# A change to a kernel

A Trainium2 kernel in raw Bass. Each change is traced through the code before it is run; then its result is given, and at the end why.

## The inputs

From the reference program:

~~~python
D_MODEL = 1024
BATCH = 1
SEQ = 256
DEPTH = 2
HEAD_DIM = 64
MIX_HALF = D_MODEL // 2
SGU_GROUPS = 4
SGU_WIDTH = MIX_HALF
SGU_GROUP_DIM = SGU_WIDTH // SGU_GROUPS
CHUNK = 128
DIFF_HEADS = MIX_HALF // (2 * HEAD_DIM)
DIFF_QK = DIFF_HEADS * 2 * HEAD_DIM
DIFF_V = DIFF_HEADS * 2 * HEAD_DIM
Q_BLOCK = 128
DIL_PAIRS = ((128, 1), (512, 4), (2048, 16))
DIL_GROUPS = len(DIL_PAIRS)
DIL_HEADS = MIX_HALF // HEAD_DIM
DIL_WIDTH = DIL_HEADS * HEAD_DIM
WIN_BLOCK = 128
CONV_WIDTH = MIX_HALF
CONV_K = 31
EVEN_IN = 2 * SGU_WIDTH + 2 * DIFF_QK + DIFF_V
ODD_IN = 2 * DIL_GROUPS * DIL_WIDTH + DIL_WIDTH + 2 * CONV_WIDTH
MIX_OUT = SGU_WIDTH + DIFF_V
N_EVEN = (DEPTH + 1) // 2
N_ODD = DEPTH // 2
N_EXPERTS = 16
N_EXPERT_GROUPS = 4
EXPERTS_PER_GROUP = N_EXPERTS // N_EXPERT_GROUPS
TOP_K = 2
EXPERT_FF = D_MODEL // 2
RMS_EPS = 1e-6
LN_EPS = 1e-5
kernel_name = 'hybrid_sgu_diffattn_dilated_conformer_moe'
~~~

The reference program's inputs, by name, type and shape:

~~~text
x: float32 [1, 256, 1024]
c: float32 [1, 1024]
norm1_g: float32 [2, 1024]
norm2_g: float32 [2, 1024]
ada_w: float32 [2, 1024, 6144]
ada_b: float32 [2, 6144]
ev_w_in: float32 [1, 1024, 2560]
ev_w_out: float32 [1, 1024, 1024]
sgu_ln_g: float32 [1, 512]
sgu_ln_b: float32 [1, 512]
sgu_w: float32 [1, 4, 128, 128]
sgu_b: float32 [1, 4, 128]
lam_q1: float32 [1, 64]
lam_k1: float32 [1, 64]
lam_q2: float32 [1, 64]
lam_k2: float32 [1, 64]
diff_subln_g: float32 [1, 128]
od_w_in: float32 [1, 1024, 4608]
od_w_out: float32 [1, 1024, 1024]
conv_w: float32 [1, 31, 512]
conv_b: float32 [1, 512]
conv_ln_g: float32 [1, 512]
conv_ln_b: float32 [1, 512]
router_w: float32 [1024, 16]
router_b: float32 [16]
moe_w_gu: float32 [2, 16, 1024, 1024]
moe_w_down: float32 [2, 16, 512, 1024]
final_g: float32 [1024]
~~~

## The kernel

This version passes the check below. Parts that the changes do not touch are left out, as marked.

~~~python
from contextlib import ExitStack
import concourse.bass as bass
from concourse import mybir
ALU = mybir.AluOpType
ACT = mybir.ActivationFunctionType
AX = mybir.AxisListType.X
F32 = mybir.dt.float32
F32R = mybir.dt.float32r
I32 = mybir.dt.int32
P = 128
D = 1024
KC = D // P
T = 2
PANELS = 7
POS = 16
SLOTS = 64
W = 512
# ... lines 18 to 21 left out
C_C, C_NG, C_ADAB, C_CONVB, C_CLG, C_CLB = 0, 8, 40, 136, 140, 144
C_CONVW = 148
C_SGUB = C_CONVW + 4 * TAPS
C_RW = C_SGUB + 4
C_ALL = C_RW + KC * 16
# ... lines 27 to 32 left out
DENSE = 10
# ... lines 34 to 104 left out
        self.slot = at % PANELS
        self.before = at // PANELS
        self.landed = 16 * (self.before + 1)
        self.done = self.before + 1
def pre_place(l, item):
    return Place(PRE_AT[l] + PRE[l].index(item))
# ... lines 111 to 114 left out
def body_place(l, item):
    return Place(BODY_AT[l] + BODY[l].index(item))
# ... lines 117 to 123 left out
NORM_ROOT = [1, 6, 7, 9, 10]
ATT_PE = ["S0 F T0 S2 T1 A0 A1 F T2 S4 T3 A2 A3 F T4 F T5 F A4 A5".split(),
# ... lines 126 to 132 stand in the diff
        h0 = 4 * j if t == 0 else 2 * (j - 2)
        return t, slice(h0, h0 + nh), nh, nk
# ... lines 135 to 138 left out
def trunk(nc, x, cols, rows, router_b, ada_w, ev_w_in, ev_w_out, sgu_w, od_w_in, od_w_out, w_gu, w_down,
          final_g, out):
    ctx = ExitStack()
    with ctx:
        def sb(name, shape, dt=F32):
            return ctx.enter_context(nc.sbuf_tensor(name, shape, dt))
        def sem(name):
            return ctx.enter_context(nc.semaphore(name))
        ring = sb("ring", [P, PANELS, KC * W])
        xs = sb("xs", [P, T, D])
        xh = sb("xh", [P, T, D])
        with nc.sbuf_tensor("hT_r", [P, KC * T * P], F32R) as hT_r:
            pass
        hT = sb("hT", [P, KC, T * P])
        gb = sb("gb", [P, 2, D])
        col = sb("col", [P, C_ALL])
        ident = sb("ident", [P, P])
        ones = sb("ones", [P, P])
# ... lines 157 to 161 left out
        HEAD, TAIL = 7168, 5632
# ... lines 163 to 165 left out
        mod = sb("mod", [P, 2, 48])
        modp = sb("modp", [P, 2, 16])
        table = sb("table", [P, 344])
        order = sb("order", [P, 16], I32)
        rb_row = sb("rb_row", [P, 16])
        with nc.sbuf_tensor("tail", [P, TAIL], F32) as tail:
            pass
        bank = [ctx.enter_context(nc.psum_tensor(f"bank{b}", [P, 512], F32)) for b in range(8)]
# ... lines 174 to 176 left out
        def view(off, *dims, base=scr):
            n = 1
            for d in dims:
                n *= d
            if base is scr and off >= HEAD:
                base, off = tail, off - HEAD
            v = base[:, off:off + n]
            if len(dims) == 2:
                v = v.rearrange("p (a b) -> p a b", a=dims[0])
            if len(dims) == 3:
                v = v.rearrange("p (a b c) -> p a b c", a=dims[0], b=dims[1])
            if len(dims) == 4:
                v = v.rearrange("p (a b c d) -> p a b c d", a=dims[0], b=dims[1], c=dims[2])
            return v
        sm = lambda off, *dims: view(off, *dims, base=small)
        cact = sm(0, 8)
        ssq, rms_t, rstd = sm(8, 2), sm(10, 2), sm(12, 2)
        shift = lambda l, s, c: mod[:, l, 24 * s + c:24 * s + c + 1]
        scale = lambda l, s, c: mod[:, l, 24 * s + 8 + c:24 * s + 9 + c]
        xshift = lambda l, c: modp[:, l, c:c + 1]
        xscale = lambda l, c: modp[:, l, 8 + c:9 + c]
        def fours(a):
            return a.rearrange("p (q c) -> p c q", c=4)
        def chunks4(a):
            return a.rearrange("p (c q) -> p c q", c=4)
# ... lines 202 to 219 left out
        lg = sm(424, 2, 16)
# ... lines 221 to 232 left out
        one2 = [sm(720 + 2 * k, 2) for k in range(6)]
# ... lines 234 to 247 left out
        qz = [view(0, 4, 256), view(3072, 4, 256)]
        wT, sgw = view(1024, 4, 128), view(3072, 4, 128)
# ... lines 250 to 256 stand in the diff
        glu = view(5120, 4, 286)
        conv = view(7168, 4, 256)
# ... lines 259 to 266 left out
        hT_all = hT[:, :, :].rearrange("p c n -> p (c n)")
        x_hi, x_lo = sb("x_hi", [P, T, D], F32R), sb("x_lo", [P, T, D], F32R)
# ... lines 269 to 286 left out
        room = view(181, 16, base=table)
        rover = view(197, 2, 16, base=table)
# ... lines 289 to 294 stand in the diff
        fgrow = gb[:, 0, :]
        front_done, half_in = sem("front_done"), sem("half_in")
        front_in = [sem("front_in0"), sem("front_in1")]
        panel_in = [sem(f"panel_in{s}") for s in range(PANELS)]
        panel_done = [sem(f"panel_done{s}") for s in range(PANELS)]
# ... lines 300 to 305 left out
        modp_full, modp_out = sem("modp_full"), sem("modp_out")
        acc_out, row_sum, rows_added = (sem(n) for n in ("acc_out", "row_sum", "rows_added"))
        late_out = sem("late_out")
        router_part, router_out, pick_step = (sem(n) for n in ("router_part", "router_out", "pick_step"))
        quarter, xh_dve = sem("quarter"), sem("xh_dve")
        part_ready, acc_ready, half_ready = (sem(n) for n in ("part_ready", "acc_ready", "half_ready"))
        ada_step = sem("ada_step")
        dve_step = sem("dve_step")
# ... lines 314 to 319 stand in the diff
        fill_dve = [sem("fill_dve0"), sem("fill_dve1")]
# ... lines 321 to 328 left out
        class_full, class_out, v_turned, merged, og_turned, out_half = (sem(n) for n in (
# ... lines 330 to 339 left out
        hi_ready, lo_ready = sem("hi_ready"), sem("lo_ready")
# ... lines 341 to 368 left out
        def emptied(l, f):
            mine = FILLS[l][f][1] in DVE_EMPTIES[l]
            n = sum((FILLS[l][g][1] in DVE_EMPTIES[l]) == mine for g in range(f + 1))
            return (fill_dve if mine else fill_act)[l], n
        def wait_fill(eng, l, f):
            pl = pre_place(l, FILLS[l][f][:2])
# ... lines 375 to 380 stand in the diff
            def load(pl, dst, src, wait):
                if wait:
                    sp.wait_ge(panel_done[pl.slot], pl.before)
                sp.dma_start(dst, src).then_inc(panel_in[pl.slot], 16)
# ... lines 385 to 404 left out
            def load_body(l):
                e = {k: k for k in range(NATURAL)}
                for at, (kind, k) in enumerate(BODY[l]):
                    if at == FRONT_AT[l]:
                        sp.wait_ge(turn_free, FRONT_FREE[l])
                        load_front(l, 0, 0)
                    if l == 1 and at == MERGED_AT:
                        sp.wait_ge(merged, 1)
                        for r in range(4):
                            for t in range(T):
# ... lines 415 to 422 stand in the diff
                        load_front(l, 1, e[NATURAL])
                    pl = body_place(l, (kind, k))
# ... lines 425 to 427 left out
                    if k not in e:
                        if k == NATURAL:
                            sp.wait_ge(order_ready, l + 1)
# ... lines 431 to 466 left out
        def _(pool):
# ... lines 468 to 479 left out
            for v in range(8):
                pool.memset(nslope[:, 0, v:v + 1], -(2.0 ** (-2 * (v // 2 + 1))))
                last = pool.memset(nslope[:, 1, v:v + 1], -(2.0 ** -(v + 1)))
# ... lines 483 to 490 left out
            pool.iota(idx, [[-1, 2 * P]], base=P + 256, channel_multiplier=1).then_inc(dist_i, 1)
# ... lines 492 to 497 left out
            pool.affine_select(out=dist[:, 1, :], in_=dist[:, 0, :], compare_op=ALU.is_ge, fill=BIG, base=0,
                               pattern=[[1, 2 * P]], channel_multiplier=-1).then_inc(dist_i, 1)
# ... lines 500 to 505 stand in the diff
                pool.tensor_tensor(to, of, minus_half.to_broadcast([P, of.shape[1]]), ALU.pow).then_inc(pow_done, 1)
            root(0)
# ... lines 508 to 517 left out
            pool.tensor_tensor(router_pick, ident[:, 0:16], ident[:, 32:48], ALU.add).then_inc(pick_step, 1)
            pool.wait_ge(pick_step, 1)
# ... lines 520 to 527 stand in the diff
        @block.tensor
        def _(pe):
            turn, misc = Turn(), Turn()
            def take(which):
                sems = turn_free if which is turn else misc_free
                if which.n:
                    pe.wait_ge(sems, which.value())
            def give(which, ins):
                ins.then_inc(turn_full if which is turn else misc_full, 1)
                which.tick()
            def transposes(blocks, which=None, rows_=P):
                which = which or turn
                b = bank[6] if which is turn else bank[7]
                take(which)
                for k, src in enumerate(blocks):
# ... lines 543 to 577 stand in the diff
                for _ in range(n):
                    pe.matmul(b[:, :], ident[:, :], ident[:, :].unsqueeze(1).to_broadcast([P, 4, P]),
                              start=True, stop=True)
            def ada_sum(acc, pl):
                take(misc)
                pe.wait_ge(panel_done[pl.slot], pl.done)
                ins = column_sums(bank[7], 0, acc, ones[:, 0:1])
                give(misc, ins)
            def column_sums(b, at, acc, one):
                for m in range(4):
                    for g in range(0, P, 32):
# ... lines 589 to 614 stand in the diff
                ins.then_inc(row_sum, 1)
# ... lines 616 to 639 left out
            def fill(l, f, cs=None):
# ... lines 641 to 645 left out
                cs = cs or range(4 * (f % 2), 4 * (f % 2) + 4)
                if f >= 4 and cs[0] == 0:
                    pe.wait_ge(*emptied(l, f - 4))
                    pe.wait_ge(*emptied(l, f - 3))
                x_part, w = (mixT if kind == "out" else hT), panel(pl.slot)
                if f % 2 == 0:
                    pe.wait_ge(panel_in[pl.slot], pl.landed)
                for c in cs:
                    if p == 0 and l == 0 and c < 4:
                        pe.wait_ge(hT_dve, c + 1)
# ... lines 656 to 665 stand in the diff
                                            start=(c == 0), stop=(c == KC - 1), skip_group_check=True)
# ... lines 667 to 671 left out
                if cs[-1] == KC - 1:
                    ins.then_inc(panel_done[pl.slot], 1)
            def attention(l, g, between):
                base = DENSE * l
# ... lines 676 to 770 left out
            def conv_part(j, *cs):
                pl, f = pre_place(1, ("out", j)), 18 + 2 * j
                w = panel(pl.slot)
                if cs[0] == 4:
# ... lines 775 to 778 left out
                    pe.wait_ge(panel_in[pl.slot], pl.landed)
# ... lines 780 to 783 left out
            def attended_T(t):
                pe.wait_ge(cout_ready, t + 1)
# ... lines 786 to 800 stand in the diff
                def late_rows(*js):
# ... lines 802 to 824 left out
                def out_part(j, t, *cs):
                    pl = pre_place(0, ("out", j))
                    pe.wait_ge(panel_in[pl.slot], pl.landed)
                    made = aout_ready if cs[0] < 4 else bout_ready
                    pe.wait_ge(turn_free, mixed[t, made])
                    if cs[0] == 4:
                        pe.wait_ge(*emptied(0, 6 + 2 * j + t))
                        if j == 0:
                            pe.wait_ge(late_out, t + 1)
                    for c in cs:
                        ins = pe.matmul(fill_bank(10 + 2 * j + t, 0)[:, :], mixT[:, c, t * P:(t + 1) * P],
                                        panel(pl.slot)[:, c, :], start=(c == 4), stop=(c == 3), skip_group_check=True)
                    if c == 3:
                        ins.then_inc(*((panel_done[pl.slot], 1) if t else (out_half, 1)))
# ... lines 839 to 867 left out
                out_part(0, 1, 4, 5, 6, 7)
# ... lines 869 to 876 stand in the diff
# ... lines 877 to 929 left out
                pe.wait_ge(*emptied(1, 17))
# ... lines 931 to 964 stand in the diff
                pe.matmul(bank[7][:, 16:32], tri[:, :], oh1[:, 1, :], start=False, stop=True)
                pe.matmul(bank[7][:, 32:48], ones[:, :], oh1[:, 0, :], start=True, stop=False)
# ... lines 967 to 974 stand in the diff
            def gather(b, ccs, slots, w):
                for c, cc in enumerate(ccs):
# ... lines 977 to 982 left out
            def gate_up(b, h, ws, first, last):
                r, done = SLOTS // len(ws), []
# ... lines 985 to 1021 left out
            def experts(l):
# ... lines 1023 to 1068 left out
                def result(b):
# ... lines 1070 to 1078 left out
                    done = down(to, actT[b % 2], ws, ccs)
# ... lines 1080 to 1098 left out
                def residual_in(k):
# ... lines 1100 to 1107 stand in the diff
                        over = pe.value_load(flag[0:1, l:l + 1])
# ... lines 1109 to 1161 left out
            for n in (0, 1):
                ada_row(n)
                keep_busy(1)
# ... lines 1165 to 1177 stand in the diff
        @block.scalar
        def _(act):
            turn = Turn()
            def turn_copy(dst, n):
                act.wait_ge(turn_full, turn.value(1))
                turn.tick()
                act.activation(dst, n, ACT.Copy).then_inc(turn_free, 1)
            def square(ph, k):
                t, j = (k % 2, k // 2) if ph % 2 else (k // 2, k % 2)
                to = view(2048 + W * k, W) if ph % 2 else xh[:, t, j * W:(j + 1) * W]
                of = xs[:, t, j * W:(j + 1) * W] if ph in (0, 1, 3) else bank[4 + k][:, :]
                return act.activation(to, of, ACT.Square, accum_out=ssq4[:, t, j:j + 1])
# ... lines 1190 to 1229 stand in the diff
                t, hs, nh, nk = att_fill(l, j)
# ... lines 1231 to 1236 left out
            def attention(l, g, between):
                base = DENSE * l
# ... lines 1239 to 1335 left out
            def odd():
# ... lines 1337 to 1356 left out
                for c in range(4):
                    act.activation(mixT[:, 4 + c, :], conv[:, c, :], ACT.Silu, scale=col[:, C_CLG + c:C_CLG + c + 1],
                                   bias=col[:, C_CLB + c:C_CLB + c + 1]).then_inc(dout_ready, 1)
# ... lines 1360 to 1364 left out
            def row_out(n):
                l, a = ROUTE_ROWS[n]
                pl = body_place(l, ("A", a))
# ... lines 1368 to 1380 stand in the diff
                    act.wait_ge(*((h_full, h_at(l, "H", g, n)) if k == 2 else (t_full, t_at(l, "H", g, n))))
                    w = width(g)
                    for c, cc in enumerate(chunks(g, n)):
                        ins = act.activation(hg_of[g][:, cc, 0:w], bank[k][:, c * w:(c + 1) * w], ACT.Identity,
                                             scale=xscale(l, cc), bias=xshift(l, cc))
                    ins.then_inc(y_free if k == 2 else t_free, 1)
                def turn_out(kind, n, dst, w):
                    act.wait_ge(t_full, t_at(l, kind, n))
                    act.activation(dst.rearrange("p a b -> p (a b)")[:, 0:w], bank[3][:, 0:w], ACT.Copy).then_inc(t_free, 1)
# ... lines 1390 to 1427 left out
            act.dma_start(xs[:, :, :], x.rearrange("(t p) d -> p t d", p=P)).then_inc(x_in, 16)
            act.wait_ge(cols_in, 16)
            act.wait_ge(consts, 4)
            act.activation(cact, col[:, C_C:C_C + 8], ACT.Silu).then_inc(cact_ready, 1)
            squares(0)
            for l in range(2):
                norm(2 * l)
# ... lines 1435 to 1444 stand in the diff
                overflow(l)
            act.wait_ge(pow_done, NORM_ROOT[4])
            act.wait_ge(fg_half, 1)
            act.activation(xh[:, 0, 0:W], xh[:, 0, 0:W], ACT.Copy, scale=rstd[:, 0:1]).then_inc(final_half, 1)
            act.wait_ge(final_half, 1)
            for t in range(T):
                act.wait_ge(final_ready, t + 1)
                act.dma_start(out[t * P:(t + 1) * P, :], xh[:, t, :]).then_inc(out_sem, 16)
            act.wait_ge(out_sem, 32)
        @block.vector
        def _(dve):
            misc = Turn()
            steps = [0]
            def step(ins):
                steps[0] += 1
                ins.then_inc(dve_step, 1)
                dve.wait_ge(dve_step, steps[0])
            def misc_in():
                dve.wait_ge(misc_full, misc.value(1))
                misc.tick()
# ... lines 1465 to 1503 left out
            def open_phase(ph):
                scale_up(ph // 2, ph % 2, range(8)).then_inc(x_ready, 1)
# ... lines 1506 to 1529 left out
            def rstd_of(ph):
                dve.wait_ge(ssq_ready, ph + 1)
                step(dve.tensor_tensor(ssq, ssq4[:, :, 0], ssq4[:, :, 1], ALU.add))
                dve.tensor_scalar(rms_t, ssq, 1.0 / D, RMS_EPS, ALU.mult, ALU.add).then_inc(pow_asked, 1)
            def tile_1(ph):
                dve.wait_ge(pow_done, NORM_ROOT[ph])
                for j in range(2):
# ... lines 1537 to 1565 stand in the diff
                if n >= 2 and (l == 0 or n >= 8):
# ... lines 1567 to 1674 left out
            def residual(l, f, k):
                j, t = k // 2, k % 2
                if t == 0:
                    dve.wait_ge(out_half, 2 * l + j + 1)
# ... lines 1679 to 1690 stand in the diff
                    o = R_LAM + 128 * k
                    step(dve.tensor_tensor(lam_p[:, k, :], row[:, o:o + 64], row[:, o + 64:o + 128], ALU.mult))
                dve.tensor_reduce(lam_t[:, 0:2], lam_p, AX, ALU.add).then_inc(lam_part, 1)
# ... lines 1694 to 1747 left out
                gates_out(0, (1,))
# ... lines 1749 to 1755 stand in the diff
                ada_acc(acc_odd[0], pre_place(1, ("ada", 4)))
                ada_acc(acc_odd[1], pre_place(1, ("ada", 5)))
# ... lines 1758 to 1838 left out
                dense_scores(5)
# ... lines 1840 to 1847 stand in the diff
                    ins = dve.scalar_tensor_tensor(out=tmp[:, t, :], in0=vals[:, t, :], scalar=one[:, t:t + 1],
                                                   in1=rev16[:, 0:width], op0=ALU.is_ge, op1=ALU.mult)
# ... lines 1850 to 1859 stand in the diff
                step(dve.reciprocal(one2[0], one2[0]))
# ... lines 1861 to 1865 left out
                dve.tensor_tensor(pair_sum, q4[:, :, :, 0], q4[:, :, :, 1], ALU.add).then_inc(misc_free, 1)
# ... lines 1867 to 1888 left out
# ... lines 1889 to 1906 stand in the diff
                step(dve.tensor_tensor(rg[:, 2:4, :], gates, one2[3].unsqueeze(2).to_broadcast([P, 2, 16]), ALU.mult))
                dve.tensor_copy(rg[:, 5, :], bank[7][:, 32:48]).then_inc(misc_free, 1)
                dve.wait_ge(misc_free, misc.n)
                dve.tensor_copy(rg[:, 4, :], no16)
# ... lines 1911 to 1916 stand in the diff
                step(dve.tensor_tensor(chosen, fuller.unsqueeze(1).to_broadcast([P, SORTED, SORTED]),
# ... lines 1918 to 1962 left out
                def activation(b):
                    dve.wait_ge(sil_ready, nth(l, b))
                    dve.tensor_tensor(act_t[b % 2], bank[b % 2][:, 256:512], sil[b % 2], ALU.mult).then_inc(act_ready, 1)
# ... lines 1966 to 2072 left out
            scale_up(0, 0, range(4, 8)).then_inc(x_ready, 1)
            dve.wait_ge(turn_full, 1)
# ... lines 2075 to 2082 stand in the diff
            over = experts(0)
            dve.wait_ge(tail_free, 3)
            overflow(0, over)
            tail_rstd(2)
# ... lines 2087 to 2094 stand in the diff
            overflow(1, over)
            tail_rstd(4)
            dve.wait_ge(fg_in, 16)
            dve.tensor_tensor(xh[:, 0, 0:W], bank[4][:, :], fgrow[:, 0:W], ALU.mult).then_inc(fg_half, 1)
            dve.wait_ge(pow_done, NORM_ROOT[4])
# ... lines 2100 to 2135 left out
~~~

## The check

Each version is built for the chip and then run in the instruction-level simulator with its race detector on. The run must end, and the outputs must be finite and agree with the reference within bounds. A version can fail by a data race, a semaphore race, a deadlock, NaN or inf, wrong values, a read of memory that it has not written, or a refusal by the build. The simulator fills memory that was never written with NaN and refuses most reads of bytes that still belong to an earlier tile.

## Change 1, to the kernel above

~~~diff
--- before.py
+++ after.py
@@ -126,7 +126,7 @@
           "S0 F T0 S2 F T1 A0 A1 F T2 S4 T3 A2 A3 F T4 F T5 A4 A5 F".split()]
 ATT_ACT = ["S0 S1 F T0 T1 S2 S3 F T2 T3 S4 S5 F T4 F T5 F".split(),
            "S0 S1 F T0 T1 S2 S3 T2 T3 F S4 S5 F T4 T5".split()]
-QUARTERS = [[0, 1, 2, 3], [0, 2, 1, 3]]
+QUARTERS = range(4)
 def att_fill(l, j):
     nh, nk, t = (4, P, 0) if j < 2 else (2, 2 * P, 1)
     if l == 0:
@@ -250,7 +250,7 @@
         acc_even = [gb[:, 1, 0:W], gb[:, 1, W:2 * W]]
         acc_odd = [gb[:, 0, 0:W], gb[:, 0, W:2 * W]]
         acc_experts = acc_odd + [gb[:, 1, W:2 * W], view(512, W)]
-        ROW_BANK = [bank[b] for b in (4, 5, 7, 4, 4, 5)]
+        ROW_BANK = [bank[b] for b in (4, 5, 4, 5, 4, 5)]
         def acc_of(j):
             return (acc_even if j // 2 % 2 == 0 else acc_odd)[j % 2]
         sg = gb[:, 1, :].rearrange("p (c n) -> p c n", c=4)
@@ -289,6 +289,9 @@
         target = view(229, SORTED, base=table)
         router_pick = view(272, 16, base=table)
         router_sum = view(0, 2 * P)
+        router_w, router_shift = view(0, P, base=table), view(P, 16, base=table)
+        router_row = view(P + 16, 16, base=table)
+        shifted = sm(762, 8, 16)
         key, fuller = view(243, SORTED, base=table), view(257, SORTED, base=table)
         below, chosen = view(1536, SORTED, SORTED, base=hT_all), view(1732, SORTED, SORTED, base=hT_all)
         picked = view(0, 5, SORTED, SORTED, base=hT_all)
@@ -314,6 +317,8 @@
         x_ready, ssq_ready, pow_done, xh_ready, xT_ready = (sem(n) for n in (
             "x_ready", "ssq_ready", "pow_done", "xh_ready", "xT_ready"))
         hT_dve, hT_act = sem("hT_dve"), sem("hT_act")
+        x_turned, turned_act, turned_dve = sem("x_turned"), sem("turned_act"), sem("turned_dve")
+        router_made, lo_pool, normed = sem("router_made"), sem("lo_pool"), sem("normed")
         turn_full, turn_free = sem("turn_full"), sem("turn_free")
         misc_full, misc_free = sem("misc_full"), sem("misc_free")
         fill_act = [sem("fill_act0"), sem("fill_act1")]
@@ -375,6 +380,8 @@
             eng.wait_ge(panel_done[pl.slot], pl.done)
         def fill_bank(f, l=1):
             return bank[f % 4] if l else bank[4 + f] if f < 2 else bank[(f - 2) % 4]
+        def quarter_bank(l, k):
+            return fill_bank((18 if l else 10) + k, l)
         block = ctx.enter_context(nc.Block())
         @block.sync
         def _(sp):
@@ -415,8 +422,10 @@
                                 o = 64 * (r % 2) + 32 * t
                                 sp.dma_start(og_token[r::4, t, :], og_class[o:o + 32, r // 2, :]).then_inc(og_turned, 16)
                     if (kind, k) == ("X", NATURAL):
-                        sp.wait_ge(lo_ready, 4 * (l + 1))
-                        sp.wait_ge(row_sum, 4 + 2 * l)
+                        last = pre_place(l, ("out", 1))
+                        sp.wait_ge(panel_done[last.slot], last.done)
+                        sp.wait_ge(ssq_ready, 2 * l + 2)
+                        sp.wait_ge(row_sum, 2 + 4 * l)
                         load_front(l, 1, 1)
                     if (kind, k) == ("D", NATURAL):
                         sp.wait_ge(front_done, 3 * l + 2)
@@ -500,6 +509,16 @@
             roots = [(rstd, rms_t), (mv[:, 2:3], mv[:, 3:4]), (mv[:, 2:3], mv[:, 3:4]),
                      (ms4[:, 4:8], ms4[:, 0:4]), (ms4[:, 4:8], ms4[:, 0:4]), (rstd, rms_t), (rstd, rms_t),
                      (mv[:, 2:4], mv[:, 0:2]), (rstd, rms_t), (rstd, rms_t)]
+            def low_parts(l):
+                pool.wait_ge(router_part, 2 * l + 2)
+                pool.wait_ge(pow_done, NORM_ROOT[2 * l + 1])
+                for h in range(2):
+                    o = slice(h * W, (h + 1) * W)
+                    pool.tensor_scalar(hT_all[:, o], xs[:, 0, o], rstd[:, 0:1], None, ALU.mult).then_inc(normed, 1)
+                    pool.wait_ge(normed, 2 * l + h + 1)
+                    pool.wait_ge(hi_ready, 4 * l + 2 * h + 1)
+                    pool.tensor_tensor(chunks4(x_lo[:, 0, o]), fours(hT_all[:, o]), chunks4(x_hi[:, 0, o].bitcast(F32)),
+                                       ALU.subtract).then_inc(lo_pool, 1)
             def root(n):
                 to, of = roots[n]
                 pool.wait_ge(pow_asked, n + 1)
@@ -520,8 +539,11 @@
             pool.tensor_tensor(router_pick, router_pick, ident[:, 64:80], ALU.add).then_inc(pick_step, 1)
             pool.wait_ge(pick_step, 2)
             pool.tensor_tensor(router_pick, router_pick, ident[:, 112:128], ALU.add).then_inc(pick_step, 1)
-            for n in range(5, 9):
+            root(5)
+            low_parts(0)
+            for n in range(6, 9):
                 root(n)
+            low_parts(1)
             pool.wait_ge(front_done, 6)
             pool.dma_start(fgrow, final_g.partition_broadcast(P)).then_inc(fg_in, 16)
             root(9)
@@ -543,35 +565,45 @@
                     ins = pe.transpose(b[:, k * P:(k + 1) * P], src, ident[:, :])
                 give(which, ins)
             def norm_T(ph):
-                if ph == 1:
-                    next_row(0)
-                    next_row(1)
-                if ph == 3:
-                    next_row(4)
-                    next_row(5)
-                    keep_busy(2, bank[6])
                 for b in range(4):
                     if b % 2 == 0:
-                        pe.wait_ge(xh_ready, 2 * ph + b // 2 + 1)
-                        pe.wait_ge(xh_dve, 2 * ph + b // 2 + 1)
+                        pe.wait_ge(xh_ready, ph + b // 2 + 1)
+                        pe.wait_ge(xh_dve, ph + b // 2 + 1)
                     for k in range(4):
                         c, t = 2 * b + k // 2, k % 2
                         ins = pe.transpose(bank[b][:, k * P:(k + 1) * P], xh[:, t, c * P:(c + 1) * P], ident[:, :])
                     ins.then_inc(xT_ready, 1)
-                if ph == 3:
-                    keep_busy(1, bank[6])
-                if ph == 1:
-                    next_row(2)
-                if ph % 2 == 1:
-                    pe.wait_ge(hT_dve, 4 * (ph + 1))
-                    pe.wait_ge(hT_act, 4 * (ph + 1))
+            def turn_quarter(l, k):
+                j, t = k // 2, k % 2
+                pe.wait_ge(quarter, 4 * l + k + 1)
+                for i in range(4):
+                    c = 4 * j + i
+                    ins = pe.transpose(quarter_bank(l, k)[:, i * P:(i + 1) * P], xs[:, t, c * P:(c + 1) * P], ident[:, :])
+                ins.then_inc(x_turned, 1)
+            def route_quarter(l, k):
+                j, t = k // 2, k % 2
+                if k == 0:
+                    pe.wait_ge(router_made, 2 * l + 1)
+                    pe.wait_ge(turn_free, turn.n)
+                pe.wait_ge(turned_act, 4 * l + k + 1)
+                if k == 3:
+                    pe.wait_ge(turned_dve, l + 1)
+                for i in range(4):
+                    c, o = 4 * j + i, 16 * (4 * j + i - (i == 3))
+                    ins = pe.matmul(bank[6][32 * i:32 * i + 32, t * P:(t + 1) * P], router_w[:, o:o + 32],
+                                    hT[:, c, t * P:(t + 1) * P], start=(j == 0), stop=(j == 1), skip_group_check=True)
+                if j:
+                    ins.then_inc(router_part, 1)
+            def shift_row(l):
+                take(misc)
+                pe.wait_ge(router_made, 2 * l + 2)
+                give(misc, pe.matmul(bank[7][:, 0:16], ones[:, :], router_shift, start=True, stop=True))
             def mod_by_fours(ph):
                 l = ph // 2
                 pe.wait_ge(x_ready, ph + 1)
-                pe.wait_ge(acc_out, 2 + 4 * l)
                 for a in range(4):
                     for c in range(4):
-                        ins = pe.matmul(bank[5][32 * a:32 * a + 32, 256 + c:272:4], ident[:, c::4],
+                        ins = pe.matmul(bank[7][32 * a:32 * a + 32, 64 + c:80:4], ident[:, c::4],
                                         mod[:, l, 24 + a:40:4], start=True, stop=True, skip_group_check=True)
                 ins.then_inc(modp_full, 1)
             def keep_busy(n, b=bank[5]):
@@ -589,26 +621,26 @@
                         ins = pe.matmul(b[g:g + 32, at + m:at + m + 1], acc[:, m * P + g:m * P + g + 32], one,
                                         start=True, stop=True, skip_group_check=True)
                 return ins
-            def row_products(b, pl):
-                pe.wait_ge(panel_in[pl.slot], pl.landed)
-                for c in range(KC):
+            def row_products(b, pl, cs=range(KC)):
+                if cs[0] == 0:
+                    pe.wait_ge(panel_in[pl.slot], pl.landed)
+                for c in cs:
                     g = 32 * (c % 4)
                     ins = pe.matmul(b[g:g + 32, :], cact[:, c:c + 1].to_broadcast([P, 32]), panel(pl.slot)[:, c, :],
                                     start=(c < 4), stop=(c >= 4), skip_group_check=True)
-                ins.then_inc(panel_done[pl.slot], 1)
+                if cs[-1] == KC - 1:
+                    ins.then_inc(panel_done[pl.slot], 1)
             def ada_row(n):
                 if n:
                     pe.wait_ge(acc_ready, n)
                 if n == 3:
                     keep_busy(1, bank[6])
                 row_products(bank[6], pre_place(0, ("ada", FIRST_ADA[n])))
-            def next_row(n):
-                if n == 2:
-                    pe.wait_ge(misc_free, misc.n)
-                if n >= 3:
-                    pe.wait_ge(acc_out, 1 if n == 3 else 4)
+            def next_row(n, cs=range(KC)):
+                if n in (2, 3):
+                    pe.wait_ge(acc_out, n - 1)
                 l, a = ROUTE_ROWS[n]
-                row_products(ROW_BANK[n], body_place(l, ("A", a)))
+                row_products(ROW_BANK[n], body_place(l, ("A", a)), cs)
             def next_row_sum(n):
                 pe.wait_ge(acc_out, n + 1)
                 ins = column_sums(bank[6], 4 * (n % 4), acc_experts[n % 4], thirty_second)
@@ -656,10 +688,10 @@
                     if p == 0 and l == 0 and c >= 4:
                         pe.wait_ge(hT_act, c - 3)
                     if p == 0 and l == 1 and c == 0:
-                        pe.wait_ge(hT_dve, 10)
-                        pe.wait_ge(hT_act, 10)
+                        pe.wait_ge(hT_dve, 6)
+                        pe.wait_ge(hT_act, 6)
                     if p == 0 and l == 1 and c >= 4:
-                        pe.wait_ge(hT_act if c // 2 % 2 else hT_dve, 8 + 2 * (c // 4) + c % 2 + 1)
+                        pe.wait_ge(hT_act if c // 2 % 2 else hT_dve, 4 + 2 * (c // 4) + c % 2 + 1)
                     for h in range(2):
                         if tokens:
                             ins = pe.matmul(banks[h][:, :], x_part[:, c, h * P:(h + 1) * P], w[:, c, :],
@@ -786,15 +818,16 @@
                 transposes([qT[1].rearrange("p a b -> p (a b)")[:, t * 512 + c * P:t * 512 + (c + 1) * P]
                             for c in range(4)])
                 at_turn["out"] = at_turn.get("out", turn.n)
-            def out_rows(j, t):
+            def out_rows(j, t, cs=range(4)):
                 pl = pre_place(1, ("out", j))
                 w = panel(pl.slot)
-                if t == 0 and j == 0:
-                    pe.wait_ge(turn_free, at_turn["out"])
-                for c in range(4):
+                if j == 0 and cs[0] == 0:
+                    pe.wait_ge(turn_free, turn.n if t else at_turn["out"])
+                for c in cs:
                     ins = pe.matmul(fill_bank(18 + 2 * j + t)[:, :], mixT[:, c, t * P:(t + 1) * P], w[:, c, :],
                                     start=False, stop=(c == 3), skip_group_check=True)
-                ins.then_inc(*((panel_done[pl.slot], 1) if t else (out_half, 1)))
+                if cs[-1] == 3:
+                    ins.then_inc(*((panel_done[pl.slot], 1) if t else (out_half, 1)))
             def even():
                 base = 0
                 ada = lambda j: ada_sum(acc_of(j), pre_place(0, ("ada", j)))
@@ -869,8 +902,12 @@
                 gate_rows(0, 0, (1,))
                 out_part(0, 1, 0, 1, 2, 3)
                 gate_row2(0)
-                for t in range(T):
-                    out_part(1, t, 4, 5, 6, 7, 0, 1, 2, 3)
+                turn_quarter(0, 0)
+                out_part(1, 0, 4, 5, 6, 7, 0, 1, 2, 3)
+                turn_quarter(0, 1)
+                route_quarter(0, 0)
+                shift_row(0)
+                out_part(1, 1, 4, 5, 6, 7, 0, 1, 2, 3)
             def odd():
                 for f in range(10):
                     fill(1, f)
@@ -931,34 +968,42 @@
                 pe.wait_ge(class_out, 2)
                 attention(1, 0, [[F(0, 4, 5)], [F(0, 6)], [F(0, 7)], [F(1, 4), lambda: attended_T(0), F(1, 5)],
                                  [F(1, 6)], [F(1, 7)]])
-                out_rows(0, 0)
+                out_rows(0, 0, (0, 1))
                 attended_T(1)
+                out_rows(0, 0, (2, 3))
+                out_rows(0, 1)
+                turn_quarter(1, 0)
                 out_rows(1, 0)
-                pe.wait_ge(turn_free, turn.n)
-                for j in range(2):
-                    out_rows(j, 1)
+                turn_quarter(1, 1)
+                route_quarter(1, 0)
+                shift_row(1)
+                out_rows(1, 1)
             def route(l):
-                for c in range(KC):
-                    g, o = 32 * (c % 4), C_RW + 16 * (c - (c % 4 == 3))
-                    ins = pe.matmul(bank[6][g:g + 32, 0:2 * P], col[:, o:o + 32], hT[:, c, :], start=(c < 4), stop=(c >= 4),
-                                    skip_group_check=True)
-                ins.then_inc(router_part, 1)
+                first = 4 * l
+                turn_quarter(l, 2)
+                route_quarter(l, 1)
+                next_row(first, range(4))
+                turn_quarter(l, 3)
+                route_quarter(l, 2)
+                route_quarter(l, 3)
                 take(misc)
                 pe.wait_ge(pick_step, 3)
-                keep_busy(1, bank[0])
-                pe.wait_ge(acc_out, 3)
-                pe.wait_ge(router_out, l + 1)
                 for t in range(T):
+                    pe.wait_ge(router_out, 2 * l + t + 1)
                     ins = pe.matmul(bank[7][:, t * 16:(t + 1) * 16], router_sum[:, t * P:(t + 1) * P], router_pick,
                                     start=True, stop=True)
                 give(misc, ins)
+                next_row(first, range(4, KC))
+                next_row(first + 1)
                 mod_by_fours(2 * l + 1)
                 if l == 0:
-                    next_row(3)
-                for n in range(4 * l, 3 + 3 * l):
-                    next_row_sum(n)
-                    keep_busy(l, bank[0])
-                keep_busy(2, bank[0])
+                    next_row(2)
+                    next_row_sum(0)
+                    next_row_sum(1)
+                else:
+                    next_row_sum(4)
+                    next_row_sum(5)
+                    keep_busy(3, bank[0])
                 pe.wait_ge(oh_ready, l + 1)
                 pe.matmul(bank[7][:, 0:16], tri[:, :], oh1[:, 0, :], start=True, stop=True)
                 pe.matmul(bank[7][:, 16:32], ones[:, :], oh1[:, 0, :], start=True, stop=False)
@@ -967,8 +1012,7 @@
                 ins = pe.matmul(bank[7][:, 32:48], ones[:, :], oh1[:, 1, :], start=False, stop=True)
                 give(misc, ins)
                 if l == 0:
-                    keep_busy(1, bank[0])
-                    next_row_sum(3)
+                    next_row(3)
                 else:
                     pe.wait_ge(rows_added, 2)
                     gate_row2(1)
@@ -1100,8 +1144,12 @@
                     pe.matmul(bank[4 + k][:, :], ident[:, :], xs[:, k // 2, (k % 2) * W:(k % 2) * W + W],
                               start=False, stop=False, skip_group_check=True)
                 for g, n, k in FIRST_ROWS:
-                    pe.wait_ge(lo_ready, 4 * l + 2 * n + 2)
+                    pe.wait_ge(lo_ready, 2 * l + n + 1)
+                    pe.wait_ge(lo_pool, 2 * l + n + 1)
                     rows(g, n, k)
+                if l == 0:
+                    next_row_sum(2)
+                    next_row_sum(3)
                 for b in range(BLOCKS):
                     if b == BLOCKS - 3:
                         pe.wait_ge(flag_ready, l + 1)
@@ -1165,13 +1213,11 @@
                 ada_row_sum(n)
             keep_busy(1)
             even()
-            norm_T(1)
             route(0)
             over = experts(0)
             overflow(0, over)
             norm_T(2)
             odd()
-            norm_T(3)
             route(1)
             over = experts(1)
             overflow(1, over)
@@ -1190,40 +1236,44 @@
             def squares(ph):
                 if ph == 0:
                     act.wait_ge(x_in, 16)
-                for n, k in enumerate(QUARTERS[ph // 2] if ph % 2 else range(4)):
-                    if ph % 2:
-                        act.wait_ge(quarter, 4 * (ph // 2) + n + 1)
+                for k in QUARTERS:
                     ins = square(ph, k)
                 ins.then_inc(ssq_ready, 1)
+            def quarters(l):
+                for k in QUARTERS:
+                    j, t = k // 2, k % 2
+                    act.wait_ge(quarter, 4 * l + k + 1)
+                    ins = square(2 * l + 1, k)
+                    if k == 3:
+                        ins.then_inc(ssq_ready, 1)
+                    n = 4 if k < 3 else 2
+                    act.wait_ge(x_turned, 4 * l + k + 1)
+                    act.activation(hT[:, 4 * j:4 * j + n, t * P:(t + 1) * P],
+                                   quarter_bank(l, k)[:, 0:n * P].rearrange("p (c n) -> p c n", c=n), ACT.Copy)\
+                       .then_inc(turned_act, 1)
             def tail_squares(l):
                 for k in (0, 1, 3):
                     act.wait_ge(tail_full, 4 * l + k + 1)
                     square(2 * l + 2, k).then_inc(*((ssq_ready, 1) if k == 3 else (tail_free, 1)))
             def high_part(t, h):
-                act.activation(chunks4(x_hi[:, t, h * W:(h + 1) * W]), fours(xh[:, t, h * W:(h + 1) * W]), ACT.Copy)\
-                   .then_inc(hi_ready, 1)
-            def norm(ph):
+                act.activation(chunks4(x_hi[:, t, h * W:(h + 1) * W]), fours(xs[:, t, h * W:(h + 1) * W]), ACT.Copy,
+                               scale=rstd[:, t:t + 1]).then_inc(hi_ready, 1)
+            def rows_0(ph):
                 act.wait_ge(pow_done, NORM_ROOT[ph])
                 for j in range(2):
                     of = bank[4 + j][:, :] if ph == 2 else xs[:, 0, j * W:(j + 1) * W]
                     act.activation(xh[:, 0, j * W:(j + 1) * W], of, ACT.Copy, scale=rstd[:, 0:1]).then_inc(xh_ready, 1)
-                l, s = ph // 2, ph % 2
+            def norm(ph):
+                rows_0(ph)
+                l = ph // 2
                 act.wait_ge(x_ready, ph + 1)
                 for c in ((2, 3, 6, 7) if ph else range(4, 8)):
-                    act.wait_ge(xT_ready, 4 * ph + c // 2 + 1)
+                    act.wait_ge(xT_ready, 2 * ph + c // 2 + 1)
                     act.activation(hT[:, c, :], bank[c // 2][:, 256 * (c % 2):256 * (c % 2) + 256], ACT.Identity,
-                                   scale=scale(l, s, c), bias=shift(l, s, c)).then_inc(hT_act, 1)
+                                   scale=scale(l, 0, c), bias=shift(l, 0, c)).then_inc(hT_act, 1)
                 if ph == 2:
                     for j in range(2):
                         act.activation(xs[:, 0, j * W:(j + 1) * W], bank[4 + j][:, :], ACT.Copy).then_inc(xs_back, 1)
-                if s == 1:
-                    act.wait_ge(xh_ready, 2 * ph + 2)
-                    high_part(0, 0)
-                    if l == 0:
-                        row_out(2)
-                    act.wait_ge(router_part, l + 1)
-                    act.activation(router_sum, bank[6][:, 0:2 * P], ACT.Copy).then_inc(router_out, 1)
-                    high_part(0, 1)
             def mixed_T(c0, t):
                 turn_copy(mixT[:, c0:c0 + 4, t * P:(t + 1) * P], bank[6][:, :].rearrange("p (c n) -> p c n", c=4))
             def exps(l, n, j, s_, nm, den):
@@ -1368,13 +1418,22 @@
                 act.wait_ge(panel_done[pl.slot], pl.done)
                 act.activation(acc_experts[n % 4], ROW_BANK[n][:, :], ACT.Copy).then_inc(acc_out, 1)
             def route(l):
+                for t in range(T):
+                    act.wait_ge(router_part, 2 * l + t + 1)
+                    act.activation(router_sum[:, t * P:(t + 1) * P], bank[6][:, t * P:(t + 1) * P], ACT.Copy)\
+                       .then_inc(router_out, 1)
+                act.wait_ge(pow_done, NORM_ROOT[2 * l + 1])
+                high_part(0, 0)
                 act.wait_ge(lgm_ready, l + 1)
                 act.activation(pr, lg, ACT.Exp).then_inc(pr_ready, 1)
+                high_part(1, 0)
+                row_out(4 * l)
+                high_part(0, 1)
+                row_out(4 * l + 1)
+                high_part(1, 1)
                 if l == 0:
+                    row_out(2)
                     row_out(3)
-                act.wait_ge(xh_dve, 4 * l + 4)
-                for h in range(2):
-                    high_part(1, h)
                 act.wait_ge(modp_out, l + 1)
             def experts(l):
                 def rows_in_place(g, n, k):
@@ -1435,10 +1494,7 @@
                 if l == 0:
                     turn_copy(wT, bank[6][:, :].rearrange("p (c n) -> p c n", c=4))
                 even() if l == 0 else odd()
-                squares(2 * l + 1)
-                row_out(4 * l)
-                row_out(4 * l + 1)
-                norm(2 * l + 1)
+                quarters(l)
                 route(l)
                 experts(l)
                 tail_squares(l)
@@ -1537,29 +1593,40 @@
                     of = bank[6 + j][:, :] if ph == 2 else xs[:, 1, j * W:(j + 1) * W]
                     dve.tensor_scalar(xh[:, 1, j * W:(j + 1) * W], of, rstd[:, 1:2], None, ALU.mult).then_inc(xh_dve, 1)
             def hT_rows(ph):
-                l, s = ph // 2, ph % 2
+                l = ph // 2
                 for c in ((0, 1, 4, 5) if ph else range(4)):
-                    dve.wait_ge(xT_ready, 4 * ph + c // 2 + 1)
+                    dve.wait_ge(xT_ready, 2 * ph + c // 2 + 1)
                     dve.tensor_scalar(hT[:, c, :], bank[c // 2][:, 256 * (c % 2):256 * (c % 2) + 256],
-                                      scale(l, s, c), shift(l, s, c),
+                                      scale(l, 0, c), shift(l, 0, c),
                                       ALU.mult, ALU.add).then_inc(hT_dve, 1)
-            def low_part(l, t, h):
-                dve.wait_ge(hi_ready, 4 * l + 2 * t + h + 1)
+            def router_weights(l):
+                open_phase(2 * l + 1)
+                dve.wait_ge(x_ready, 2 * l + 2)
+                w = col[:, C_RW:C_RW + P].rearrange("p (c e) -> p c e", c=KC)
+                sc_, sh_ = (mod[:, l, o:o + 8].unsqueeze(2).to_broadcast([P, KC, 16]) for o in (32, 24))
+                dve.tensor_tensor(router_w.rearrange("p (c e) -> p c e", c=KC), w, sc_, ALU.mult).then_inc(router_made, 1)
+                step(dve.tensor_tensor(shifted, w, sh_, ALU.mult))
+                dve.tensor_reduce(router_shift, shifted.rearrange("p c e -> p e c"), AX, ALU.add).then_inc(router_made, 1)
+            def shift_row_out():
+                misc_in()
+                dve.tensor_copy(router_row, bank[7][:, 0:16]).then_inc(misc_free, 1)
+            def last_quarter_turned(l):
+                dve.wait_ge(x_turned, 4 * l + 4)
+                dve.tensor_copy(hT[:, 6:8, P:2 * P], quarter_bank(l, 3)[:, 2 * P:4 * P].rearrange("p (c n) -> p c n", c=2))\
+                   .then_inc(turned_dve, 1)
+            def low_part(l, h):
+                dve.wait_ge(hi_ready, 4 * l + 2 * h + 2)
                 o = slice(h * W, (h + 1) * W)
-                dve.tensor_tensor(chunks4(x_lo[:, t, o]), fours(xh[:, t, o]), chunks4(x_hi[:, t, o].bitcast(F32)),
-                                  ALU.subtract).then_inc(lo_ready, 1)
+                dve.scalar_tensor_tensor(out=chunks4(x_lo[:, 1, o]), in0=fours(xs[:, 1, o]), scalar=rstd[:, 1:2],
+                                         in1=chunks4(x_hi[:, 1, o].bitcast(F32)), op0=ALU.mult, op1=ALU.subtract)\
+                   .then_inc(lo_ready, 1)
             def norm(ph):
-                l, s = ph // 2, ph % 2
-                if s:
-                    rstd_of(ph)
                 tile_1(ph)
                 dve.wait_ge(x_ready, ph + 1)
                 hT_rows(ph)
                 if ph == 2:
                     for j in range(2):
                         dve.tensor_copy(xs[:, 1, j * W:(j + 1) * W], bank[6 + j][:, :]).then_inc(xs_back, 1)
-                if s == 1:
-                    low_part(l, 0, 0)
             def scores(l, n, j, s_, nm, d):
                 t, hs, nh, nk = att_fill(l, j)
                 dve.wait_ge(score_done, n + 1 if l else n + 2 - n % 2)
@@ -1679,12 +1746,12 @@
                 else:
                     wait_fill(dve, l, f + k)
                 tmp = view((9728 if l else 8192) + 512 * (k % 2), 512)
-                sem_, n = emptied(l, f + QUARTERS[l].index(k))
+                sem_, n = emptied(l, f + k)
                 dve.tensor_tensor(tmp, fill_bank(f + k, l)[:, :], gb[:, 0, j * W:(j + 1) * W], ALU.mult).then_inc(sem_, 1)
                 dve.wait_ge(sem_, n)
                 xx = xs[:, t, j * W:(j + 1) * W]
                 dve.tensor_tensor(xx, xx, tmp, ALU.add).then_inc(quarter, 1)
-                dve.wait_ge(quarter, 4 * l + QUARTERS[l].index(k) + 1)
+                dve.wait_ge(quarter, 4 * l + k + 1)
             def even():
                 dve.wait_ge(rows_in, 16)
                 for k in range(2):
@@ -1749,7 +1816,9 @@
                 residual(0, 10, 0)
                 residual(0, 10, 1)
                 gate_row2_out(0)
+                router_weights(0)
                 residual(0, 10, 2)
+                shift_row_out()
                 residual(0, 10, 3)
             def odd():
                 step(dve.memset(glu[:, :, 0:TAPS - 1], 0.0))
@@ -1840,8 +1909,12 @@
                 token_weights(1)
                 token_out(1)
                 dve.wait_ge(xs_back, 4)
-                for k in QUARTERS[1]:
-                    residual(1, 18, k)
+                residual(1, 18, 0)
+                router_weights(1)
+                residual(1, 18, 1)
+                residual(1, 18, 2)
+                shift_row_out()
+                residual(1, 18, 3)
             def first_place(vals, width, one, tmp):
                 step(dve.tensor_reduce(one, vals, AX, ALU.max))
                 for t in range(T):
@@ -1850,10 +1923,16 @@
                 step(ins)
                 step(dve.tensor_reduce(one, tmp, AX, ALU.max))
             def route(l):
+                last_quarter_turned(l)
+                rstd_of(2 * l + 1)
                 misc_in()
-                logits = bank[7][:, 0:32].rearrange("p (t e) -> p t e", t=2)
-                step(dve.tensor_reduce(one2[0], logits, AX, ALU.max))
-                dve.tensor_tensor(lg, logits, one2[0].unsqueeze(2).to_broadcast([P, 2, 16]), ALU.subtract)\
+                dve.wait_ge(pow_done, NORM_ROOT[2 * l + 1])
+                for t in range(T):
+                    ins = dve.scalar_tensor_tensor(out=lg[:, t, :], in0=bank[7][:, t * 16:(t + 1) * 16],
+                                                   scalar=rstd[:, t:t + 1], in1=router_row, op0=ALU.mult, op1=ALU.add)
+                step(ins)
+                step(dve.tensor_reduce(one2[0], lg, AX, ALU.max))
+                dve.tensor_tensor(lg, lg, one2[0].unsqueeze(2).to_broadcast([P, 2, 16]), ALU.subtract)\
                    .then_inc(lgm_ready, 1)
                 dve.wait_ge(pr_ready, l + 1)
                 step(dve.tensor_reduce(one2[0], pr, AX, ALU.add))
@@ -1889,18 +1968,17 @@
                 ins.then_inc(oh_ready, 1)
                 dve.wait_ge(oh_ready, l + 1)
                 dve.wait_ge(modp_full, l + 1)
-                dve.tensor_copy(modp[:, l, :], bank[5][:, 256:272]).then_inc(modp_out, 1)
+                dve.tensor_copy(modp[:, l, :], bank[7][:, 64:80]).then_inc(modp_out, 1)
                 if l == 1:
                     dve.wait_ge(row_sum, 6)
                     dve.tensor_tensor(mod[:, 1, 40:48], bank[6][:, 0:8], col[:, C_ADAB + 88:C_ADAB + 96], ALU.add)\
                        .then_inc(rows_added, 1)
-                low_part(l, 1, 0)
+                low_part(l, 0)
                 misc_in()
                 step(dve.scalar_tensor_tensor(out=rg[:, 0:2, :], in0=bank[7][:, 0:32].rearrange("p (t e) -> p t e", t=2),
                                               scalar=1.0, in1=oh1, op0=ALU.add, op1=ALU.mult))
                 slot_map(pcur[0], rg, 0)
-                for t in range(T):
-                    low_part(l, t, 1)
+                low_part(l, 1)
                 step(dve.tensor_tensor(gates, pr, oh1, ALU.mult))
                 step(dve.tensor_reduce(one2[3], gates, AX, ALU.add))
                 step(dve.reciprocal(one2[3], one2[3]))
@@ -1911,6 +1989,7 @@
                 dve.tensor_copy(rgs[:, 0:4, 2:NATURAL], rg[:, 0:4, 2:NATURAL])
                 step(dve.scalar_tensor_tensor(out=key, in0=rg[:, 5, NATURAL:16], scalar=16.0, in1=no16[:, NATURAL:16],
                                               op0=ALU.mult, op1=ALU.add))
+                dve.wait_ge(lo_pool, 2 * l + 2)
                 step(dve.tensor_tensor(below, key.unsqueeze(1).to_broadcast([P, SORTED, SORTED]),
                                        key.unsqueeze(2).to_broadcast([P, SORTED, SORTED]), ALU.is_lt))
                 step(dve.tensor_reduce(fuller, below, AX, ALU.add))
@@ -2075,8 +2154,6 @@
             dve.wait_ge(dist_i, 2)
             distances()
             even()
-            open_phase(1)
-            norm(1)
             dve.wait_ge(rb_in, 16)
             dve.wait_ge(slots_ready, 7)
             route(0)
@@ -2087,8 +2164,6 @@
             open_phase(2)
             norm(2)
             odd()
-            open_phase(3)
-            norm(3)
             route(1)
             over = experts(1)
             dve.wait_ge(tail_free, 6)
~~~

### Trace

1. The hunks in order.
 - QUARTERS becomes `range(4)`; ROW_BANK becomes 4,5,4,5,4,5.
 - New views: `router_w` (table 0:128), `router_shift` (128:144), `router_row` (144:160) and `shifted`.
 - New semaphores: `x_turned`, `turned_act`, `turned_dve`, `router_made`, `lo_pool`, `normed`.
 - `quarter_bank` is added, and SP changes its waits before a `gb` load.
 - Pool gains `low_parts`.
 - PE loses `norm_T(1)` and `norm_T(3)`. It gains `turn_quarter`, `route_quarter` (bank 6) and `shift_row` (bank 7). `mod_by_fours` moves from bank 5 to bank 7 columns 64:80.
 - `row_products`, `next_row` and `out_rows` can be split; the hT counts drop from 8/10 to 4/6; `even`, `odd` and `route` are reordered; `experts` gains row sums 2 and 3.
 - ACT gains `quarters`, a scaled `high_part` and a new `route`.
 - DVE gains `router_weights`, `shift_row_out`, `last_quarter_turned` and scaled logits. The `low_part` and `residual` indices change.

2. Algebra. The old logits were w·(scale·rstd·x + shift). The new ones are `scalar=rstd[:, t:t + 1]` times x·(w·scale), plus `router_row`, the sum of w·shift. `router_w` uses mod columns 32:40 and the shift uses 24:32, which are the lambdas' offsets for s=1. The algebra agrees.

3. Quarter banks. Layer 0: `fill_bank(10+k, 0)` is bank[(8+k)%4], so banks 0,1,2,3. Layer 1: bank[(18+k)%4], so 2,3,0,1. `turn_quarter` waits `quarter` 4l+k+1. DVE increments that after its product has read the bank and after xs is updated, so transposing xs into the same bank is ordered.

4. hT. Does ACT cover all of it? For k=0,1,2 it copies four chunks; for k=3 two (4:6). DVE copies `hT[:, 6:8, P:2 * P]` from columns 256:512. PE waits `turned_act` 4l+k+1 and, for k=3, `turned_dve` l+1. All eight chunks of both tiles are present.

5. Router weight slices. i=0,1,2 give o=0,16,32 (j=0) and 64,80,96 (j=1). i=3 gives o=16·2=32 and 16·6=96, ending at 128. The wanted experts for i=3 are the last 16 of the slice, on partitions 112:128, which `router_pick` selects with `ident[:, 112:128]`. No access leaves `router_w`.

6. Accumulation in bank 6. The output is `bank[6][32 * i:32 * i + 32, t * P:(t + 1) * P]`, with `start=(j == 0), stop=(j == 1)`. By hand, for quadrant i=0:
 - k=0: j=0, t=0, start; columns 0:128 written, bits set.
 - k=1: j=0, t=1, start; columns 128:256 written.
 - k=2: j=1, t=0, no start; columns 0:128, meant to add.
 - k=3: j=1, t=1, no start; columns 128:256, meant to add.

 Does the start of k=1 reach columns 0:128? The Trainium skill on PSUM says that a first matmul clears the written bits over the whole 2 KiB bank on each quadrant written, whichever columns it writes, and leaves the data. So k=1 clears the bits of columns 0:128 in that quadrant. At k=2 those bits are clear, and the matmul overwrites the partial sum of chunks 0–3.

7. Could other ordering rescue it? PE issues `route_quarter(0, 0)` in `even`, then in `route` quarters 1, 2, 3. Layer 1 does the same. TensorE matmuls complete in program order, and nothing between k=1 and k=2 sets bits in bank 6 columns 0:128: `next_row(first, range(4))` goes to bank 4 and `turn_quarter(l, 3)` to bank 3 or 1. The other quadrants follow the same sequence. Tile 1 is right, since k=3 follows its own start without another between. Tile 0 therefore keeps only chunks 4–7 of its router product. The removed code wrote both tiles in one matmul with `start=(c < 4)` and one start per quadrant, so it had no such clash.

8. Effect. `router_sum[:, 0:128]` holds finite values from half the features. The logits of tokens 0–127 lose 512 of 1024 features, so expert choices and gates change for many of them. No NaN arises from this: the overwritten columns hold real products. `skip_group_check=True` turns off the group check for these matmuls.

9. Bank 7 sharing. After `give(misc, ins)` for the logits, PE runs `mod_by_fours` into bank 7 columns 64:80, with no wait on `misc_free`, while DVE may be reading columns 0:32. Later DVE copies `bank[7][:, 64:80]` after `oh_ready`, the same semaphore that releases PE's `bank[7][:, 0:16]` matmul. The bytes are disjoint and the bank and quadrants are the same. The Trainium skill calls this a collision when both land together, even at disjoint columns. Bank 6 has a similar pair: ACT may read columns 0:128 once `router_part` is 2l+1 while quarter 3 writes 128:256. Whether this is reported depends on actual overlap and on a bank-wide test; byte ranges alone show no race.

10. `low_parts`. ACT's order is (0,0), (1,0), (0,1), (1,1), so `hi_ready` reaches 4l+1..4l+4. Pool waits 4l+1 and 4l+3, DVE 4l+2 and 4l+4: each matches its part. Pool's scratch is hT_all 0:1024, written only after `router_part` 2l+2, when PE has finished reading hT. DVE's `picked` covers 0:845 and comes after `lo_pool` 2l+2; `below` starts at 1536. No overlap remains.

11. Roots and deadlock. `low_parts(0)` follows root(5), which gives `pow_done` 6 = NORM_ROOT[1]; `low_parts(1)` follows root(8), which gives 9. `rstd_of` waits `ssq_ready` 2l+2, incremented at k=3. `router_part` reaches 2l+2 without Pool's later roots. No cycle shows.

12. Row banks. Row 2 in bank 4 waits `acc_out` 1 and row 3 in bank 5 waits 2, each after the ACT copy of the earlier row. SP's `row_sum` thresholds 2 and 6 match two sums in layer 0 and four plus two in layer 1. What else table 0:160 holds stands in lines left out.

13. Weighing. The lost partial sum of tile 0 happens on every schedule, in both layers, and gives finite wrong routing. The bank sharing of step 9 is the rival: if a bank-level detector fires on it, the run would stop earlier as a race. The forecast is wrong values.

Verdict before the run: it gives wrong values (chance of passing: 7 in 100).

### Result

The version failed with a data race.

~~~text
PsumBankConflict: PSUM bank conflict (core 0): Activation READ(bank3) and the earlier DVE READ(bank3) both use PSUM bank 3, partitions 0-31, and nothing orders them: the earlier instruction is DVE instruction #185 and engine Activation is only synchronized with DVE instructions through #184.
Prior Instruction I-5986 : DVE TensorCopy wait:S[x_turned]>=4 out=[dt.float32@hT_set+1664:[[2048, 128], [256, 2], [1, 128]]] in=[dt.float32@bank3_set+256:[[512, 128], [1, 256]]]  update:S[turned_dve]++1
Current Instruction I-5048 : ACT Activation wait:S[x_turned]>=4 out=[dt.float32@hT_set+1152:[[2048, 128], [256, 2], [1, 128]]] in=[dt.float32@bank3_set:[[512, 128], [1, 256]], 0, 1, 0] func=ActivationFunctionType.Copy  update:S[turned_act]++1
~~~

## Trying a fix

The message sets the current ACT copy of bank3 columns 0:256, waiting `x_turned` 4, against DVE instruction #185, a copy of columns 256:512 on the same wait; ACT is synchronized with DVE only through #184. In layer 0, `quarter_bank(0, 3)` is bank 3. `quarters` takes n=2 chunks at k=3 and `last_quarter_turned` the other two; one PE increment releases both, and nothing separates two engines in one bank. Layer 1 repeats it in bank 1. DVE must wait for ACT's `turned_act`, which keeps the split. The same slip stands in step 9's pairs: ACT's tile 0 read against quarter 3 in bank 6, and DVE against `mod_by_fours` and the `tri` matmul in bank 7. Step 6's second start also needs mending.

~~~diff
--- before.py
+++ after.py
@@ -592,5 +592,5 @@
                     c, o = 4 * j + i, 16 * (4 * j + i - (i == 3))
                     ins = pe.matmul(bank[6][32 * i:32 * i + 32, t * P:(t + 1) * P], router_w[:, o:o + 32],
-                                    hT[:, c, t * P:(t + 1) * P], start=(j == 0), stop=(j == 1), skip_group_check=True)
+                                    hT[:, c, t * P:(t + 1) * P], start=(k == 0), stop=(j == 1), skip_group_check=True)
                 if j:
                     ins.then_inc(router_part, 1)
@@ -602,4 +602,5 @@
                 l = ph // 2
                 pe.wait_ge(x_ready, ph + 1)
+                pe.wait_ge(misc_free, misc.n)
                 for a in range(4):
                     for c in range(4):
@@ -1006,4 +1007,5 @@
                     keep_busy(3, bank[0])
                 pe.wait_ge(oh_ready, l + 1)
+                pe.wait_ge(modp_out, l + 1)
                 pe.matmul(bank[7][:, 0:16], tri[:, :], oh1[:, 0, :], start=True, stop=True)
                 pe.matmul(bank[7][:, 16:32], ones[:, :], oh1[:, 0, :], start=True, stop=False)
@@ -1420,5 +1422,5 @@
             def route(l):
                 for t in range(T):
-                    act.wait_ge(router_part, 2 * l + t + 1)
+                    act.wait_ge(router_part, 2 * l + 2)
                     act.activation(router_sum[:, t * P:(t + 1) * P], bank[6][:, t * P:(t + 1) * P], ACT.Copy)\
                        .then_inc(router_out, 1)
@@ -1613,4 +1615,5 @@
             def last_quarter_turned(l):
                 dve.wait_ge(x_turned, 4 * l + 4)
+                dve.wait_ge(turned_act, 4 * l + 4)
                 dve.tensor_copy(hT[:, 6:8, P:2 * P], quarter_bank(l, 3)[:, 2 * P:4 * P].rearrange("p (c n) -> p c n", c=2))\
                    .then_inc(turned_dve, 1)
~~~

ACT finishes each last-quarter read before DVE starts; banks 6 and 7 pass between engines only after a completed read. The start at k=0 clears the bits once per quadrant, so k=1 overwrites and k=2 and k=3 add. The new waits close no visible cycle: `pair_sum` and the `modp` copy need only PE work issued earlier. The risk lies in left-out lines: the `misc_free` count, what else lives in `table`, and SP's lowered `row_sum` threshold. Chance of passing: 66 in 100.

The patched version passed the check.

The run confirms the patched version in the simulator; it was not run on a chip. The wait on `turned_act` cures the fault by putting the two half copies one after the other. An ACT copy of all four chunks at k=3, with the DVE copy and PE's wait on `turned_dve` removed, should also end this pair; that was not run. The start at k=0 and the waits for banks 6 and 7 were not tested alone, so none is proven needed. "need only PE work issued earlier" is too narrow: `pair_sum` also follows ACT's `pr_ready` and Pool's `pow_done`. "only after a completed read" does not fit the hand-overs from PE, which follow a completed write: in bank 6 ACT now waits for the last of the router writes.

## Why change 1 failed

The rule that decides is in the message itself: two engines on one PSUM bank and the same partitions must be ordered, read against read included. Before the change each engine had banks of its own: in `norm(1)` and `norm(3)` DVE took chunks 0, 1, 4, 5 and ACT the others, so banks 0 and 2 against banks 1 and 3.

A chip could be harmed too where the reads overlap in time: the Trainium skill's PSUM page measured a ScalarE read with a VectorE read on one bank and quadrant as raising `PSUM_COLLISION`, with wrong data for colliding readers.

The trace in hindsight. Step 4 stopped short; what it states holds. It had both reads, ACT's "two (4:6)" and DVE's "columns 256:512", and checked only that all of hT is filled. It never asked whether two engines released by one semaphore value may read one bank, although step 3 had listed the banks.

Step 9 stated the bank rule but ended on "byte ranges alone show no race", which is the wrong test: the checker goes by bank, partitions and missing order. Its words that a report "depends on actual overlap" are not borne out either: the message names only the missing order. Its bank 6 and bank 7 pairs are likely further conflicts in the failing version (not run alone); the patched version orders them with waits.

Step 6's lost partial sum follows from the PSUM page's zero region and likely stands in the failing version too (not run alone); the patched version starts only at k=0. Step 13 forecast wrong values from it, and that forecast was false: the run stopped as a race, the case that step 13 had set aside, and on step 4's pair of reads, which it did not weigh.

To carry over. When a change lets two engines use one PSUM bank, check that a wait orders the two accesses or that they use different banks or different 32-partition quadrants; disjoint columns are not enough, and two reads need the order as well.
